# A change to a kernel

A Trainium2 kernel in raw Bass. Each change is traced through the code before it is run; then its result is given, and at the end why.

## The inputs

From the reference program:

~~~python
D_MODEL = 1024
BATCH = 1
SEQ = 512
DEPTH = 1
GRID_W = 64
HEAD_DIM_A = 128
N_Q_HEADS_A = 8
N_KV_HEADS_A = 2
ROPE_THETA = 10000.0
Q_BLOCK = 128
HEAD_DIM_B = 64
N_HEADS_PER_DIL = 4
DIL_PAIRS = ((128, 1), (512, 4), (2048, 16))
N_HEADS_B = N_HEADS_PER_DIL * len(DIL_PAIRS)
BAND_BLOCK = 64
N_REL_BUCKETS = 32
REL_MAX_DIST = 1024
D_FF = 4 * D_MODEL
D_PLE = 256
NORM_EPS = 1e-6
NEG_INF = -1e30
SPLIT_SIZES = (
    N_Q_HEADS_A * HEAD_DIM_A,
    N_KV_HEADS_A * HEAD_DIM_A,
    N_KV_HEADS_A * HEAD_DIM_A,
    N_HEADS_B * HEAD_DIM_B,
    N_HEADS_B * HEAD_DIM_B,
    N_HEADS_B * HEAD_DIM_B,
    D_MODEL,
    D_MODEL,
)
D_IN_PROJ = sum(SPLIT_SIZES)
MEM_LEN = 256
RET_HEADS = 4
RET_HEAD_DIM = 128
RET_WIDTH = RET_HEADS * RET_HEAD_DIM
DIFF_HEADS = 4
DIFF_HALF_DIM = 64
DIFF_V_DIM = 2 * DIFF_HALF_DIM
DIFF_WIDTH = DIFF_HEADS * DIFF_V_DIM
MIX_WIDTH = RET_WIDTH + DIFF_WIDTH
IN_COLS = 4 * RET_WIDTH + 3 * DIFF_WIDTH
MEM_HEADS = 4
D_FF_2 = 2816
EPS = 1e-6
def setup_inputs(seed=0):
    out = dict(first_inputs(seed))
    for name, value in second_inputs(seed + 1).items():
        if name != "x":
            out[name + "_2"] = value
    return out
def setup_inputs(seed=0):
    import zlib
    import numpy as np
    out = dict(_drawn_inputs(seed))
    spreads = {}
    factors = {'norm_mix_g': 6.079,
     'b_gate': 8.0,
     'q_norm_g': 8.0,
     'k_norm_g': 8.0,
     'norm_ple_g': 7.14,
     'norm_ffn1_2': 5.686,
     'ret_norm_2': 8.0,
     'diff_q_norm_2': 8.0,
     'diff_k_norm_2': 8.0,
     'diff_norm_2': 8.0,
     'norm_mem_q_2': 8.0,
     'norm_mem_kv_2': 8.0,
     'mem_q_norm_2': 8.0,
     'mem_k_norm_2': 8.0,
     'norm_ffn2_2': 8.0,
     'norm_out_2': 2.88}
    for name, (base, spread) in spreads.items():
        noise = np.random.default_rng([zlib.crc32(name.encode()), seed]).standard_normal(out[name].shape)
        drawn = base * np.exp(spread * noise) if base else spread * noise
        out[name] = __import__('jax').numpy.asarray(drawn.astype(out[name].dtype))
    for name, factor in factors.items():
        out[name] = (out[name] * factor).astype(out[name].dtype)
    return out
~~~

## The kernel

This version passes the check below. Parts that the changes do not touch are left out, as marked.

~~~python
import itertools
import math
import numpy as np
S = 512
DM = 1024
KT = DM // 128
MEM = 256
EPS = 1e-6
NEG = -1e30
LAM_INIT = 0.8 - 0.6
GAINS = ["norm_mix_g", "norm_mlp_g", "norm_ple_g", "final_norm_g", "norm_ffn1_2", "norm_mix_2",
         "norm_mem_q_2", "norm_mem_kv_2", "norm_ffn2_2", "norm_out_2"]
# ... lines 13 to 19 left out
NCOLS = _at
# ... lines 21 to 85 left out
    def mark(self, *events):
        self.count += self.by
        for event in events:
            EVENTS[event] = (self, self.count)
        return self.handle, self.by
# ... lines 91 to 93 left out
    def wait_ge(self, *events):
        for event in events:
            if event is None or self.dry:
                continue
            signal, value = EVENTS[alias.get(event, event)]
            if self.passed.get(signal, 0) < value:
                self.passed[signal] = value
                self.eng.wait_ge(signal.handle, value)
# ... lines 102 to 104 left out
    def then_inc(self, *args):
        return self
# ... lines 107 to 110 left out
        self.ap, self.after, self.free, self.slots, self.i = ap, after, ("free", name), None, 0
# ... lines 112 to 128 left out
    def take(self):
        i = self.free()[0][1]
        del self.idle[i]
        self.made[0] += 1
        use = Use((self.name, self.made[0]), self.slots[i], self.ends[i])
        use.i, use.slots, self.ends[i] = i, self, use.free
        return use
# ... lines 136 to 170 left out
PE, ACT, DVE, POOL = range(4)
# ... lines 172 to 179 left out
LENGTHS = {
# ... lines 181 to 186 left out
    "b_turn_lo": ((ACT, 1.2), (DVE, 1.4)), "b_pv": ((PE, 1.6),), "b_out": ((DVE, .7),), "b_done": ((ACT, .6), (DVE, .7)),
    "rope": ((DVE, .7), (ACT, 1.2)), "rope_turn": ((DVE, 2.1),), "rope_mean": ((PE, .4),), "rope_rms": ((ACT, .7), (DVE, .4)),
    "rope_add": ((DVE, .7),), "rope_out": ((ACT, .6), (DVE, .7)), "va": ((ACT, 1.6),), "va_lo": ((DVE, 1.8),),
    "a_s": ((PE, .7),), "a_max": ((DVE, .7), (ACT, .6)), "a_div": ((DVE, .15), (ACT, 1.22)), "a_div_v": ((DVE, 1.05),), "a_turn": ((PE, .44),), "a_split": ((ACT, .6), (DVE, .7)),
    "a_pv": ((PE, 2.7),), "a_out": ((ACT, .6), (DVE, .7)), "gz": ((DVE, .7),), "mix": ((ACT, 1.2), (DVE, 2.1)),
    "mix_lo": ((ACT, .6), (DVE, .7)), "add_x": ((DVE, .7),), "rows": ((ACT, .6),), "rows_lo": ((DVE, .75),),
    "relu": ((DVE, .7), (ACT, 1.2)), "act_lo": ((DVE, .7),), "silu": ((DVE, .7), (ACT, .6), (POOL, 1.4)), "swi": ((DVE, .7), (ACT, .6)),
    "p_rows": ((ACT, .6),), "ple": ((DVE, .7), (ACT, .6)), "ple_add": ((DVE, 1.4),), "two": ((DVE, 1.4), (ACT, 1.8), (DVE, 2.1)),
    "x_final": ((DVE, .75),), "df": ((DVE, .7), (ACT, .6)), "df_mean": ((PE, 1.27),), "df_rms": ((ACT, 1.8), (DVE, 1.4)),
    "df_out": ((DVE, .7),), "df_lo": ((ACT, .6), (DVE, .7)), "rf": ((DVE, .7),), "rf_lo": ((ACT, .6), (DVE, .7)), "rg": ((DVE, .7),),
    "dv": ((ACT, 1.6),), "dv_lo": ((DVE, 1.8),), "rv": ((DVE, 2.4), (ACT, 3.4)), "rv_lo": ((DVE, 1.4),), "silu_r": ((ACT, .6),),
    "hn": ((ACT, 1.2),), "hn_mean": ((PE, 1.27),), "hn_rms": ((ACT, 1.8), (DVE, 1.4)), "hn_out": ((DVE, 1.),), "hn_lo": ((ACT, .6), (DVE, .7)),
    "d_s": lambda j, i, *a: ((PE, .4 + .33 * i),), "d_map": lambda j, i, *a: ((DVE, .6 + .27 * i), (ACT, .6 + .2 * i)),
    "d_r": ((DVE, .4),), "d_scale": lambda j, i, *a: ((ACT, .3 + .1 * i),), "d_scale_v": lambda j, i, *a: ((DVE, .2 + .08 * i),), "d_sub": lambda j, i, *a: ((DVE, .27 + .14 * i),), "d_turn": lambda j, i, *a: ((PE, .11 + .11 * i),),
    "d_lo": lambda j, i, *a: ((ACT, .3 + .1 * i), (DVE, .3 + .13 * i)),
    "d_pv": ((PE, 1.8),), "r_s": lambda j, i, *a: ((PE, .68 - .17 * i),), "r_dec": lambda j, i, *a: ((DVE, .7 - .13 * i),),
    "r_lo": lambda j, i, *a: ((ACT, .6 - .1 * i), (DVE, .7 - .13 * i)), "r_pv": ((PE, 1.8),),
    "mem_rows": ((ACT, .4),), "mem_lo": ((DVE, .43),), "mk": ((DVE, .43), (ACT, .4)), "mk_mean": ((PE, 1.27),), "mk_rms": ((ACT, 1.2), (DVE, .9)),
    "mk_out": ((DVE, .9),), "mk_lo": ((ACT, .8), (DVE, .9)), "vm": ((ACT, .8),), "vm_lo": ((DVE, .9),), "mq": ((DVE, .7), (ACT, .6)),
# ... lines 206 to 212 stand in the diff
        self.hi, self.lo = (key, "h"), (key, "l")
class Panel:
    def __init__(self, i, off, spec, ops, use, n, first, blocks, low):
        self.i, self.off, self.spec, self.ops, self.use, self.n, self.first = i, off, spec, ops, use, n, first
        self.blocks, self.low, self.ncol = blocks, low, len(spec[3])
        self.width = spec[2] * self.ncol
        if i < 2:
            self.cuts = [slice(0, 256), slice(256, 512), slice(512, 1024)]
        elif low == "dma":
            self.cuts = [slice(0, self.width)]
        else:
            self.cuts = [slice(o, min(o + 512, self.width)) for o in range(0, self.width, 512)]
        self.done, self.landed = ("used", i), ("raw", i)
    def piece(self, k):
        return next(c for c, cut in enumerate(self.cuts) if k * self.ncol < cut.stop)
def build(nc, d):
# ... lines 229 to 236 left out
    O_W, O_G, O_U, O_T, O_R, O_S, O_K = 0, 32, 36, 40, 56, 60, 64
    O_X, O_A, O_B, O_C, O_D, O_E = 70, 86, 118, 150, 182, 214
# ... lines 239 to 241 left out
    ALL = Slots("bank", banks)
    FIL, JOB = (Slots("bank", banks, ids, ALL) for ids in (range(4), range(4, 8)))
    NW = 4
    wh_t = [at(f"wh{i}", [128, 1024], O_W + 8 * i, F32R) for i in range(NW)]
    wl_t = [at(f"wl{i}", [128, 1024], O_W + 8 * i + 4, F32R) for i in range(NW)]
    raw_t = [at(f"raw{i}", [128, 1024], O_W + 8 * i + 4) for i in range(NW)]
    T = Slots("tmp", [at(f"tmp{i}", [128, 512], o) for i, o in enumerate([O_T + 2 * i for i in range(6)] + [O_U, O_U + 2])])
    rsq_t = [at(f"rsq{i}", [128, 512], O_T + 12 + 2 * i) for i in range(2)]
# ... lines 250 to 254 left out
    cols_t = at("cols_sb", [128, NCOLS], O_K + 2.75)
# ... lines 256 to 258 left out
    mat_r = at("m1024r", [128, 128], O_K, F32R)[:, :]
# ... lines 260 to 276 left out
    HALF = slice(0, 256), slice(256, 512)
# ... lines 278 to 280 left out
    xs = x_t[:, :].rearrange("p (k n) -> p k n", k=KT)
    plan, panels, jobs = [], [], []
    clock = [0.0] * 4
    began = [0.0]
    orders = [[], [], []]
    taken = [[], [], []]
    def mark(*events):
        placed.update((event, began[0]) for event in events)
    def fit(engine, length):
        when = began[0]
        for start, end in taken[engine - 1]:
# ... lines 292 to 297 left out
    def put(name, *args):
        plan.append((name, args))
        lengths = LENGTHS.get(name, ())
        lengths = lengths(*args) if callable(lengths) else lengths
        first = {}
        for engine, length in lengths:
            if engine == PE:
                clock[PE] = began[0] = max(clock[PE], began[0]) + length
            else:
                when = fit(engine, length)
                first.setdefault(engine, when)
                began[0] = when + length
            began[0] += .1
        for engine in (ACT, DVE, POOL):
            orders[engine - 1].append((first.get(engine, began[0]), len(plan), name, args))
        mark((name,) + tuple(itertools.takewhile(lambda a: isinstance(a, int), args)))
        if args and isinstance(args[0], Panel):
            mark(("evicted", args[0].i))
        if args and isinstance(args[0], Norm):
            mark((name, args[0].key))
        if name in ("rows_lo", "act_lo", "hn_lo"):
            mark(*[("made", a.key) for a in args if isinstance(a, Tile)])
        for use in LAST_READ.get(name, lambda *args: ())(*args):
            use.slots.idle[use.i] = began[0]
    def spawn(job, after=0.0, rank=1):
# ... lines 323 to 339 left out
        began[0] = clock[PE]
# ... lines 341 to 349 left out
    def take(name, ks, n0, ops, use, n=512, ncol=128, first=True, blocks=None, low="vector"):
        ks = list(ks)
        cols = n0 if isinstance(n0, np.ndarray) else np.arange(n0, n0 + ncol)
        off = panels[-1].off + 128 * panels[-1].width if panels else 0
        panels.append(Panel(len(panels), off, (name, ks, len(ks), cols), ops, use, n, first, blocks, low))
        return panels[-1]
# ... lines 356 to 375 left out
    def side_by_side(specs, cut):
        ps = []
        for name, ks, n0, ops, ring, job in specs:
# ... lines 379 to 387 left out
    def panel(name, ks, n0, ops, ring, job=None, after=0, **kw):
# ... lines 389 to 403 left out
    class Norm:
# ... lines 405 to 408 left out
        def square(self, k, src, after, scale=None):
# ... lines 410 to 413 left out
        def add(self, k):
# ... lines 415 to 427 left out
    h1 = Tiles("h1", O_A, KT)
    n1 = Norm("n1", who="vector")
    QO, KO, VO, QB, KB_, VB, GA, GB = 0, 1024, 1280, 1536, 2304, 3072, 3840, 4864
# ... lines 431 to 441 left out
    OFFS = (0, NX0, NX0 + NX1)
# ... lines 443 to 472 left out
    def qk_local(pr, g, i):
        def job(p):
            yield [("rms", "n1"), (T, 1)]
            t = T.take()
            put("qkb", p, pr, g, i, t)
            yield
            put("qkb_lo", pr, g, i, t)
        return job
# ... lines 481 to 601 left out
    def mix(nb):
        def job(p):
            yield [("gz", 0, nb), ("gz", 1, nb)]
            put("mix", p, nb, zs[0, nb], zs[1, nb], ybs[nb])
            yield [mixed[nb].after]
            put("mix_lo", nb, zs[0, nb])
            mark(("made", mixed[nb].key))
# ... lines 609 to 624 stand in the diff
    put("load", 3)
    for k in range(KT):
        began[0] = 3 + 1.7 * k
        put("row1", k)
        if k in (0, 1, 3):
            for i in range(2):
                put("piece", i, (0, 1, None, 2)[k])
    for k in range(KT):
        clock[PE] = max(clock[PE], placed["row1", k]) + 1.36
        put("mm1", k)
        if k == 3:
            put("prep", 2, 0)
    put("prep", 2, 1)
    for i in (4,):
        put("load", i)
    put("prep", 3, 0)
    put("prep", 3, 1)
    for k in range(KT):
        began[0] = placed["row1", k]
# ... lines 644 to 693 left out
    for nb in range(6):
        gates(nb)
    for nb in range(KT):
# ... lines 697 to 704 left out
    def residual(scale, nb, then=None):
# ... lines 706 to 724 left out
    for nb in range(KT):
# ... lines 726 to 728 left out
        def __init__(self, tag, h, n_hidden, w2, scale, hidden, after, last=None):
# ... lines 730 to 816 left out
    for nb in range(KT):
# ... lines 818 to 827 left out
        n4b.bank = ALL.take()
# ... lines 829 to 833 left out
        for nb in range(KT):
# ... lines 835 to 867 left out
        after = F2
# ... lines 869 to 926 left out
    def tok_panel(name, n0, ops, job, blocks, low="vector"):
# ... lines 928 to 935 left out
    def head_norm(key, b, gain, dst, gate=None):
# ... lines 937 to 1015 left out
    def load_mem():
        yield [(MR, KT), (SA, 1)]
        mem_raw.extend(MR.take() for _ in range(KT))
        put("load_mem")
        began[0] = clock[PE] + 5
# ... lines 1021 to 1180 left out
    for nb in range(4):
# ... lines 1182 to 1187 left out
    for nb in range(4):
# ... lines 1189 to 1191 left out
    for nb in range(4):
# ... lines 1193 to 1196 left out
    for nb in range(4, KT):
# ... lines 1198 to 1200 left out
    last_bank, last_use, last_u, x_before = [], [], [], {}
    def last_sum(nb, now):
        yield [(T, 1), (SA, 0 if nb else 1)]
        nz.square(nb, x[nb], now)
        nz.add(nb)
        put("x_gain", nb)
    def last_halves(w2, ks, acts):
        idle((ALL, 8), (U, 1), (R, 1))
        ps = [take(w2, ks, 128 * nb, acts, [ALL.take(), ALL.take()]) for nb in range(KT - 3, KT)]
        sq = {}
        last_bank.extend(ALL.take() for _ in range(2))
        last_use.append(R.take())
        last_u.append(U.take())
        for nb in range(KT - 3, KT):
            x_before[nb] = x_now(nb)
        over = []
        def end(h):
# ... lines 1218 to 1228 stand in the diff
                idle((T, 1))
                put("mm_half", p.i, h)
                clock[PE] += 3 * p.spec[2] * .12
# ... lines 1232 to 1244 stand in the diff
    while jobs:
        beat()
        clock[PE] += .1
    landed, cast, added = ([Signal(f"{n}{i}", 16) for i in range(NW)] for n in ("landed", "cast", "added"))
    pieces = [[Signal(f"piece{i}_{c}", 16) for c in range(3)] for i in range(2)]
    loaded = {}
    def load_signal(name):
        if name not in loaded:
            loaded[name] = Signal("loaded_" + name, 16)
        return loaded[name]
    banked = Signal("banked")
    rounded, computed = Signal("rounded"), Signal("act_computed")
    rest_left, evicted = Signal("rest_left"), Signal("dve_computed")
    rest_left_g, summed = Signal("rest_left_g"), Signal("pool_computed")
    def source(p):
        return d["wts"][p.off:p.off + 128 * p.width].rearrange("(p n) -> p n", p=128)
    def tensor(e, gate):
# ... lines 1262 to 1273 left out
        def three(use, out, lh, ll, rh, rl, after_h=(), after_l=()):
# ... lines 1275 to 1324 left out
        def mean_mm(norm):
            use, n = norm.bank, norm.n
            gate.wait_ge((norm.key, "mean_h"), ("mat_r",))
            mm(use, use.ap[:, 0:n], mat_r, rsqr_t[0][:, 0:n])
            gate.wait_ge((norm.key, "mean_l"))
            mm(use, use.ap[:, 0:n], mat_r, rsqr_t[1][:, 0:n]).then_inc(*banked.mark((norm.key, "mean")))
        def table(bs):
            gate.wait_ge(("tables",))
            for n, gs in enumerate(((0,), (1, 2))):
                use = bs[n]
                for g in gs:
                    at_, cols = OFFS[g], NX1 if g else NX0
# ... lines 1337 to 1405 left out
        def rope_mean(key, s, use, j):
            gate.wait_ge((key, "sq"), ("mats",))
# ... lines 1408 to 1427 left out
        def feature_mean(key, s, use, m="m128"):
            gate.wait_ge((key, "sq"))
# ... lines 1430 to 1457 left out
        def ret_scores(j, i, use):
            q, k = feats["rq", j], feats["rk", j]
            n, qs_, ks = 512 - 128 * i, slice(128 * i, 512), slice(128 * i, 128 * i + 128)
# ... lines 1461 to 1463 left out
            mm(use, use.ap[:, 0:n], k.l[:, ks], q.h[:, qs_]).then_inc(*banked.mark(("r_s", j, i)))
# ... lines 1465 to 1494 left out
        def last_mean(h, t):
            use = last_bank[h]
            gate.wait_ge(("half_sum", h, 1))
            mm(use, use.ap[:, 0:256], mat_r.bitcast(F32), nz.sum.ap[:, HALF[h]])
            gate.wait_ge(("half_sq", KT - 1, h))
            mm(use, use.ap[:, 0:256], mat_r.bitcast(F32), t.ap[:, 0:256]).then_inc(*banked.mark(("last_mean", h), t.free))
        steps = {"warm": warm, "mm": panel_part, "mm1": first_two, "mm_half": token_half, "mean_mm": mean_mm, "table": table,
# ... lines 1502 to 1507 left out
        for name, args in plan:
            if name in steps:
                steps[name](*args)
    def scalar(e, gate):
# ... lines 1512 to 1517 left out
        def copy(out, in_, **kw):
            return e.activation(out, in_, FN.Copy, **kw)
        def square(out, in_, **kw):
            return e.activation(out, in_, FN.Square, **kw)
        def rsqrt(key, v, ln, y2):
            k = v.shape[0]
            tables(EXP)
            gate.wait_ge(("mats",))
            e.activation(ln, v, FN.Ln, bias=eps_c[0:k, :]).then_inc(*computed.mark((key, "ln")))
            gate.wait_ge((key, "ln"))
# ... lines 1528 to 1533 stand in the diff
            p = panels[i]
            gate.wait_ge(("raw", i, c))
            copy(wh_t[i][:, p.cuts[c]], raw_t[i][:, p.cuts[c]]).then_inc(*rounded.mark(("hi", i, c)))
        def prep(i, c):
            if i >= len(panels) or c >= len(panels[i].cuts):
                return
            p = panels[i]
            wh, wl = wh_t[i % NW][:, p.cuts[c]], wl_t[i % NW][:, p.cuts[c]]
# ... lines 1542 to 1544 left out
            else:
                gate.wait_ge(p.landed, ("used", i - NW) if i >= NW else None)
                copy(wh, raw_t[i % NW][:, p.cuts[c]]).then_inc(*rounded.mark(("hi", i, c)))
        def row1(k):
            gate.wait_ge(("x", k), ("cols",))
            copy(h1[k].h, x[k], scale=col("norm_mix_g", k)).then_inc(*computed.mark(h1[k].hi))
        def norm_square(norm, k, src, now, scale, t):
            gate.wait_ge(now, t.after)
            kw = {} if scale is None else {"scale": scale}
            square(t.ap[:, 0:norm.n], src, **kw).then_inc(*computed.mark((norm.key, "sq", k)))
        def round_mats():
            gate.wait_ge(("mats",))
            copy(mat_r, mat["m1024"]).then_inc(*computed.mark(("mat_r",)))
# ... lines 1558 to 1567 left out
        def local_v(pr, g, use, use2):
            gate.wait_ge(("vb_turn", pr, g), ("toe",))
            first = (0, 5, 9)[g]
# ... lines 1571 to 1609 left out
        def rope_in(p, key, gain, t, s, g):
            gate.wait_ge((key, "t"), g.after, s.after)
            copy(g.ap[:, :], t.ap[:, :], scale=col(gain)).then_inc(*computed.mark((key, "g")))
            square(s.ap[:, :], t.ap[:, :]).then_inc(*computed.mark((key, "sq")))
# ... lines 1614 to 1661 left out
        def relu(p, t, dst, norm):
            gate.wait_ge(("evicted", p.i))
            square(t.ap[:, :], t.ap[:, :]).then_inc(*computed.mark(("sqd", p.i)))
            gate.wait_ge(("sqd", p.i), dst.after)
            copy(dst.h, t.ap[:, :]).then_inc(*computed.mark(dst.hi))
        def silu(p, t, dst, norm):
            tables(SILU)
            gate.wait_ge(("evicted", p.i))
            e.activation(t.ap[:, :], t.ap[:, :], FN.Silu).then_inc(*computed.mark(("silu", p.i)))
# ... lines 1671 to 1715 left out
        def diff_in(p, key, t, s):
            gate.wait_ge(("evicted", p.i), s.after)
            square(s.ap[:, :], t.ap[:, :]).then_inc(*computed.mark((key, "sq")))
# ... lines 1719 to 1744 left out
        def head_norm_in(key, use, t, s):
            gate.wait_ge((key[0] + "_pv", key[1]), t.after, s.after)
            copy(t.ap[:, :], use.ap[:, :]).then_inc(*computed.mark((key, "t")))
            square(s.ap[:, :], use.ap[:, :]).then_inc(*computed.mark((key, "sq"), use.free))
# ... lines 1749 to 1751 left out
        def mem_key(p, j, i, t, s):
            gate.wait_ge(("evicted", p.i), s.after)
            square(s.ap[:, 0:MEM], t.ap[:, 0:MEM]).then_inc(*computed.mark(("mk_sq", j, i)))
# ... lines 1755 to 1767 left out
        def mem_query(p, j, i, t, s):
            gate.wait_ge(("evicted", p.i), s.after)
            square(s.ap[:, :], t.ap[:, :]).then_inc(*computed.mark(("mq_sq", j, i)))
# ... lines 1771 to 1797 left out
        def x_gain(nb):
            gate.wait_ge((nz.key, "sq", nb))
            copy(x[nb], x[nb], scale=col("norm_out_2", nb)).then_inc(*computed.mark(("xg", nb, 0), ("xg", nb, 1)))
        def half_x(p, nb, h, t):
            hs = x[nb][:, HALF[h]]
            gate.wait_ge(("half_x", nb, h), t.after)
            square(t.ap[:, 0:256], hs).then_inc(*computed.mark(("half_sq", nb, h)))
            if nb < KT - 1:
                gate.wait_ge(("half_sq", nb, h))
                copy(hs, hs, scale=col("norm_out_2", nb)).then_inc(*computed.mark(("xg", nb, h)))
        def last_r(h):
            use, hs = last_bank[h], HALF[h]
            out, ln, y2 = use.ap[:, 0:256], rsq_t[0][:, hs], rsq_t[1][:, hs]
            tables(EXP)
            gate.wait_ge(("last_mean", h), last_u[0].after)
            rsqrt(("last", h), out, ln, y2)
            gate.wait_ge((("last", h), "rms"))
            copy(use.ap[:, 256:512], last_use[0].ap[:, hs]).then_inc(*computed.mark(("last_r", h)))
# ... lines 1816 to 1822 stand in the diff
                 "a_div": head_div, "a_split": head_split, "a_out": head_out, "mix": mix, "mix_lo": mix_lo, "rows": rows, "relu": relu,
                 "silu": silu, "swi": swi, "p_rows": p_rows, "ple": ple, "two": two, "lambda": lambdas, "dv": dv, "rv": rv,
                 "silu_r": silu_r, "df": diff_in, "df_rms": feature_rms, "hn_rms": feature_rms,
                 "df_lo": lambda t, dst: lo_part(t, dst, (dst.key, "y")), "hn_lo": lambda t, dst: lo_part(t, dst, (dst.key, "y")),
                 "rf_lo": lambda t, dst: lo_part(t, dst, (dst.key, "t")), "d_map": diff_map, "d_scale": diff_scale, "d_lo": diff_lo, "r_lo": ret_lo,
                 "hn": head_norm_in, "mem_rows": mem_rows, "mk": mem_key, "mk_rms": key_rms, "mk_lo": key_lo, "vm": v_mem,
                 "mq": mem_query, "mq_lo": query_lo, "mq_rms": query_rms, "m_max": mem_max, "m_div": mem_div, "m_lo": mem_lo, "m_out": mem_out,
                 "x_gain": x_gain, "half_x": half_x, "last_r": last_r}
        for _, _, name, args in sorted(orders[ACT - 1], key=lambda entry: entry[:2]):
            if name in steps:
                steps[name](*args)
    def vector(e, gate):
# ... lines 1835 to 1838 left out
        def newton(key, v, out, ln, y2, *ends):
            gate.wait_ge((key, "y2"))
            e.scalar_tensor_tensor(y2, v, EPS, y2, ALU.add, ALU.mult).then_inc(*evicted.mark((key, "d1")))
            gate.wait_ge((key, "d1"))
            return e.scalar_tensor_tensor(out, y2, 3.0, ln, ALU.subtract, ALU.mult, reverse0=True)
        def start():
            e.memset(T.slots[0][:, 0:256], 0.0).then_inc(*evicted.mark(("zeroed",)))
        def piece(i, c):
            p = panels[i]
            gate.wait_ge(("hi", i, c))
            sub(wl_t[i][:, p.cuts[c]], raw_t[i][:, p.cuts[c]], wh_t[i][:, p.cuts[c]]).then_inc(*rest_left.mark(("lo", i, c)))
        def prep(i, c):
            if i >= len(panels) or c >= len(panels[i].cuts) or panels[i].low != "vector":
                return
            cut = panels[i].cuts[c]
            gate.wait_ge(("hi", i, c))
            sub(wl_t[i % NW][:, cut], raw_t[i % NW][:, cut], wh_t[i % NW][:, cut]).then_inc(*rest_left.mark(("lo", i, c)))
        def row1(k):
            gate.wait_ge(h1[k].hi)
            e.scalar_tensor_tensor(h1[k].l, x[k], col("norm_mix_g", k), h1[k].h.bitcast(F32), ALU.mult, ALU.subtract).then_inc(*evicted.mark(h1[k].lo))
        def norm_add(norm, k):
# ... lines 1860 to 1862 left out
            gate.wait_ge((norm.key, "sq", k), norm.sum.after if k == 1 else (norm.key, "sum", k - 1))
            first = norm.ts[0].ap[:, 0:norm.n] if k == 1 else s
            tt(s, first, t, ALU.add).then_inc(*evicted.mark((norm.key, "sum", k), norm.ts[k].free, norm.ts[0].free if k == 1 else None))
# ... lines 1866 to 1879 left out
        def table(bs):
            gate.wait_ge(("tables",))
            for n, (lo, hi) in enumerate(((0, NX0), (NX0, NHOT))):
                gate.wait_ge(("table", n))
                tt(tab_t[:, lo:hi], bs[n].ap[0:4, 0:hi - lo], mask_t[:, lo:hi], ALU.add).then_inc(*evicted.mark(("biased",), bs[n].free))
# ... lines 1885 to 1904 left out
        def local_v_lo(pr, g, use, use2):
            first = (0, 5, 9)[g]
# ... lines 1907 to 1912 left out
        def local_scores(pr, n, bs):
            q = pairs[pr]
            g, blks = GROUPS[n]
            for e_ in range(2):
# ... lines 1917 to 1919 left out
                if not pr:
                    gate.wait_ge(h1[KT - 1].lo, ("n1", "sum", KT - 1))
                if blks == (1, 2):
                    s = use.ap[:, :].rearrange("p (b k) -> p b k", b=2)
                    tt(g0[:, 1:3, :], s, bias0.unsqueeze(1).to_broadcast([128, 2, 256]), ALU.add).then_inc(*evicted.mark(("bb", pr, n, e_), use.free))
                    gate.wait_ge(("bb", pr, n, e_))
                    e.tensor_reduce(q.nm[:, e_, 0, 1:3], g0[:, 1:3, :], X, ALU.max, negate=True).then_inc(*evicted.mark(("bmax", pr, n, e_, 0)))
                elif blks == (0, 3):
                    p0_, p3 = g0[:, 0, 64:256], g0[:, 3, 0:192]
                    tt(p0_, use.ap[:, 0:192], bias0[:, 64:256], ALU.add).then_inc(*evicted.mark(("bb0", pr, e_)))
                    tt(p3, use.ap[:, 256:448], bias0[:, 0:192], ALU.add).then_inc(*evicted.mark(("bb3", pr, e_), use.free))
# ... lines 1931 to 1934 left out
                else:
                    bt = bias_t[g][:, (2 * pr + e_) * 128:(2 * pr + e_) * 128 + 128]
                    s = use.ap[:, :].rearrange("p (c k) -> p c k", c=4)
                    tt(g12[g], s, bt.unsqueeze(1).to_broadcast([128, 4, 128]), ALU.add).then_inc(*evicted.mark(("bb", pr, n, e_), use.free))
# ... lines 1939 to 1946 left out
        def lse_max(pr, use):
# ... lines 1948 to 1954 left out
            e.tensor_reduce(w[:, 0, :, :].rearrange("p e c -> p c e"), q.z_t.rearrange("p (c e b) -> p c e b", c=4, e=2), X, ALU.add).then_inc(*evicted.mark(("bw0", pr)))
# ... lines 1956 to 1962 left out
            tt(q.den, w[:, 0, :, :], w[:, 1, :, :], ALU.add).then_inc(*evicted.mark(("bd1", pr)))
            gate.wait_ge(("bd1", pr))
            tt(q.den, q.den, w[:, 2, :, :], ALU.add).then_inc(*evicted.mark(("bd2", pr)))
# ... lines 1966 to 2001 left out
        def local_out(pr, e_, n, use, o):
            if n:
                dst = o.ap[64 * e_:64 * e_ + 64, :]
                gate.wait_ge(("b_pv", pr, e_, n), ("b_out", pr, e_, 0))
                tt(dst, dst, use.ap[0:64, :], ALU.add).then_inc(*evicted.mark(("b_out", pr, e_, 1), use.free))
# ... lines 2007 to 2012 left out
        def rope_turn(key, t, s, g, u):
# ... lines 2014 to 2016 left out
            gate.wait_ge((key, "sq"))
            tt(t.ap[:, :], g.ap[:, :], cos, ALU.mult).then_inc(*evicted.mark((key, "c"), g.free))
        def rope_add(key, t, u, s, j, dst):
            gate.wait_ge((key, "c"))
            tt(t.ap[:, :], t.ap[:, :], u.ap[:, :], ALU.add).then_inc(*evicted.mark((key, "cu"), (key, "y"), u.free))
# ... lines 2022 to 2024 left out
        def rope_rms(key, s, use, j, u):
            if j is None:
                newton(key, use.ap[:, :], s.ap[:, :], rsq_t[0][:, :], rsq_t[1][:, :]).then_inc(*evicted.mark((key, "rms"), use.free, u.free))
                return
            o, t1, t2 = scale_a[j]
            newton(key, use.ap[:, 0:4], o, t1, t2).then_inc(*evicted.mark((key, "rms"), use.free))
# ... lines 2031 to 2071 left out
        def mix(p, nb, za, zb, small):
# ... lines 2073 to 2077 left out
            tt(za.ap[:, :], za.ap[:, :], zb.ap[:, :], ALU.add).then_inc(*evicted.mark(("mix", nb), zb.free))
# ... lines 2079 to 2098 left out
        def silu(p, t, dst, norm):
# ... lines 2100 to 2104 left out
        def fgg_mul():
            o0, o1 = COLS["final_norm_g"][0], COLS["norm_ffn1_2"][0]
            tt(fgg, cols_t[:, o0:o0 + KT], cols_t[:, o1:o1 + KT], ALU.mult).then_inc(*evicted.mark(("fgg",)))
# ... lines 2108 to 2110 left out
        def ple_add(p, nb, small, t, was, now):
# ... lines 2112 to 2114 left out
            tt(x[nb], x[nb], t.ap[:, :], ALU.add).then_inc(*evicted.mark(now, t.free))
        def two(na, nb_, n, t):
# ... lines 2117 to 2121 left out
            newton(n.key, t.ap[:, :], n.r.ap[:, :], rsq_t[0][:, :], rsq_t[1][:, :]).then_inc(*evicted.mark(("two_n",), t.free, nb_.u.free))
            gate.wait_ge(("two_n",))
            tt(n.r.ap[:, :], n.r.ap[:, :], na.r.ap[:, :], ALU.mult).then_inc(*evicted.mark((n.key, "rms")))
        def x_final(nb, was, now, norm):
            gate.wait_ge(was, ("n4a", "sq", nb), ("n4b", "sq", nb), h4[nb].lo)
            e.scalar_tensor_tensor(x[nb], x[nb], col("final_norm_g", nb), norm.r.ap[:, :], ALU.mult, ALU.mult).then_inc(*evicted.mark(now, ("x_final", nb)))
        def tab_constants():
# ... lines 2129 to 2131 left out
            tt(mgain, cols_t[:, oq:oq + 2], cols_t[:, ok:ok + 2], ALU.mult).then_inc(*evicted.mark(("gains",)))
            o = COLS["lam"][0]
            tt(lprod, cols_t[:, o:o + 4:2], cols_t[:, o + 1:o + 4:2], ALU.mult).then_inc(*evicted.mark(("lprod",)))
        def lambdas(use):
            gate.wait_ge(("lexp",))
            e.scalar_tensor_tensor(nlam, lexp[:, 1:2], -LAM_INIT, lexp[:, 0:1], ALU.add, ALU.subtract).then_inc(*evicted.mark(("lam",)))
# ... lines 2138 to 2145 left out
        def rv(p, c, t0, t1):
            gate.wait_ge(p.done, ("rcol", "n5"))
            for i in range(4):
                q2, n2 = rv_sums[c, i]
                src = p.use[i // 2].ap[:, 256 * (i % 2):256 * (i % 2) + 256]
                e.tensor_reduce(q2, src.rearrange("p (h c) -> p h c", h=2), X, ALU.add).then_inc(*evicted.mark(("rv_q", c, i)))
# ... lines 2152 to 2173 left out
        def feature_rms(key, s, use, u):
            newton(key, use.ap[:, :], s.ap[:, :], rsq_t[0][:, :], rsq_t[1][:, :]).then_inc(*evicted.mark((key, "rms"), use.free, u.free))
# ... lines 2176 to 2192 left out
        def diff_sub(j, i, P):
# ... lines 2194 to 2196 left out
            e.scalar_tensor_tensor(a0, a0, rc[:, 0:1], a1, ALU.mult, ALU.add).then_inc(*evicted.mark(("d_sub", j, i), P[1].free))
# ... lines 2198 to 2226 left out
        def key_rms(j, s, use, u):
            newton(("mk", j), use.ap[:, 0:MEM], s[0].ap[:, 0:MEM], rsq_t[0][:, 0:MEM], rsq_t[1][:, 0:MEM]).then_inc(*evicted.mark((("mk", j), "rms"), use.free, u.free))
# ... lines 2229 to 2242 left out
        def query_sum(j, s0, s1):
            gate.wait_ge(("mq_sq", j, 0), ("mq_sq", j, 1))
            tt(s0.ap[:, :], s0.ap[:, :], s1.ap[:, :], ALU.add).then_inc(*evicted.mark(("mq_sum", j), s1.free))
        def query_rms(j, use):
            o, t1, t2 = scale_m[j]
            newton(("mq", j), use.ap[:, 0:4], o, t1, t2).then_inc(*evicted.mark(("mq_rms", j), use.free))
# ... lines 2249 to 2273 left out
        def mem_out_lo(j, bs):
            for i, use in enumerate(bs):
# ... lines 2276 to 2278 left out
        def half_x(p, nb, h, t):
            hs = x[nb][:, HALF[h]]
            gate.wait_ge(("done", p.i, HALF[h].start), x_before[nb])
            e.scalar_tensor_tensor(hs, p.use[h].ap[:, 0:256], 0.5, hs, ALU.mult, ALU.add).then_inc(*evicted.mark(("half_x", nb, h), p.use[h].free))
        def half_sum(p, nb, h, t):
            if nb < KT - 1:
                acc, n = nz.sum.ap[:, HALF[h]], nb - (KT - 3)
                gate.wait_ge(("half_sq", nb, h), ("half_sum", h, 0) if n else (nz.key, "sum", KT - 4))
                tt(acc, acc, t.ap[:, 0:256], ALU.add).then_inc(*evicted.mark(("half_sum", h, n), t.free))
            else:
                hs = x[nb][:, HALF[h]]
                gate.wait_ge(("half_sq", nb, h))
                e.tensor_scalar(hs, hs, col("norm_out_2", nb), None, ALU.mult, ALU.bypass).then_inc(*evicted.mark(("xg", nb, h)))
        def last_r(h):
# ... lines 2293 to 2302 stand in the diff
        def spread(a, i):
            ap = a[:, :]
            return bass.AP(ap.tensor, a[:, 128 * i:128 * i + 1].offset, [list(ap.ap)[0], [384, i + 1], [1, 128]])
        steps = {"start": start, "piece": piece, "prep": prep, "prep_dma": prep, "row1": row1, "add": norm_add, "mean": mean, "rms": rms,
                 "rcol": rcolumns, "table": table, "qkb": local_qk, "qkb_lo": local_qk_lo, "vb": local_v, "vb_lo": local_v_lo,
# ... lines 2308 to 2311 left out
                 "rows_lo": rows_lo, "relu": relu, "act_lo": act_lo, "silu": silu, "swi": swi, "fgg": fgg_mul, "ple": ple,
# ... lines 2313 to 2321 left out
        for _, _, name, args in sorted(orders[DVE - 1], key=lambda entry: entry[:2]):
            if name in steps:
                steps[name](*args)
    def gpsimd(e, gate):
        def load_panel(i):
            if i < len(panels) and panels[i].low == "dma":
                p = panels[i]
                gate.wait_ge(("used", i - NW) if i >= NW else None)
                e.dma_start(wh_t[i % NW][:, 0:p.width], source(p)).then_inc(*cast[i % NW].mark(("hi", i, 0)))
        def prep(i, c):
            if i < len(panels) and panels[i].low == "dma" and c == 0:
                p = panels[i]
                gate.wait_ge(("minus", i))
                e.dma_start(wl_t[i % NW][:, 0:p.width], source(p), accum_op=ALU.add).then_inc(*added[i % NW].mark(("lo", i, 0)))
            if i >= len(panels) or c >= len(panels[i].cuts) or panels[i].low != "gpsimd":
                return
            cut = panels[i].cuts[c]
            gate.wait_ge(("hi", i, c))
            e.tensor_tensor(wl_t[i % NW][:, cut], raw_t[i % NW][:, cut], wh_t[i % NW][:, cut].bitcast(F32), ALU.subtract).then_inc(*rest_left_g.mark(("lo", i, c)))
        def norm_add(norm, k):
            if norm.who != "gpsimd" or k == 0:
                return
            s, t = norm.sum.ap[:, 0:norm.n], norm.ts[k].ap[:, 0:norm.n]
            gate.wait_ge((norm.key, "sq", k), norm.sum.after if k == 1 else (norm.key, "sum", k - 1))
            first = norm.ts[0].ap[:, 0:norm.n] if k == 1 else s
            e.tensor_tensor(s, first, t, ALU.add).then_inc(*summed.mark((norm.key, "sum", k), norm.ts[k].free, norm.ts[0].free if k == 1 else None))
        def silu(p, t, dst, norm):
            gate.wait_ge(("silu", p.i))
            e.tensor_tensor(t.ap[:, :], t.ap[:, :], norm.r.ap[:, :], ALU.mult).then_inc(*summed.mark(("silu_r", p.i)))
        def last_out(h):
            gate.wait_ge((("last", h), "rms"))
# ... lines 2353 to 2367 stand in the diff
        def load_piece(i, c):
            cut = panels[i].cuts[c]
            e.dma_start(raw_t[i][:, cut], source(panels[i])[:, cut]).then_inc(*pieces[i][c].mark(("raw", i, c)))
        def load_panel(i):
            if i >= len(panels) or panels[i].low == "dma":
                return
            p = panels[i]
            gate.wait_ge(("used", i - NW) if i >= NW else None)
            e.dma_start(raw_t[i % NW][:, 0:p.width], source(p)).then_inc(*landed[i % NW].mark(p.landed))
        def load_mats():
            load("mats", mats_t[:, :], d["mats"], ("mats",))
        def load_table():
            load("tables", relb_t[:, :], d["relb"])
            load("tables", hot_t[:, :], d["hot"])
            load("tables", mask_t[:, :], d["mask"], ("tables",))
        def spread_table():
            gate.wait_ge(("biased",))
            load("row", tab_d, tab_t[:, :].unsqueeze(1).to_broadcast([4, COPIES, NHOT]), ("row",))
        def toeplitz():
            gate.wait_ge(("row",))
            for g, wd in enumerate((256, 128, 128)):
                for hd in range(4):
                    src = bass.AP(tab_d.tensor, tab_d.offset + hd * COPIES * NHOT + OFFS[g] + 127, [[NHOT - GO, COPIES], [-1, GO], [1, wd]])
                    load("toe", bias_t[g][:, hd * wd:hd * wd + wd], src, ("toe",))
            load("sel", sel_t[:, :], d["sel"], ("sel",))
            load("rope", rope_t[:, :], d["rope"], ("rope",))
        def reload_x():
            gate.wait_ge(panels[way_out[0]].done)
            for k in range(KT):
                load(f"x{k}", x[k], d["xT"][128 * k:128 * k + 128, :], ("x", k, 0))
        def load_p(k, t):
            gate.wait_ge(t.after)
            load(f"p{k}", t.ap[:, :], d["pT"][128 * k:128 * k + 128, :], ("p", k))
        def load_tab(i):
            gate.wait_ge(tabs[i].after)
            load(f"tab{i % 2}", tabs[i].ap[:, :], d["ali" if i < 4 else "dec"][i % 4], ("tab", i))
        def load_mem():
# ... lines 2405 to 2422 stand in the diff
        for signal in signals:
            signal.count, signal.handle = 0, ctx.enter_context(nc.semaphore("s_" + signal.name))
        block = ctx.enter_context(nc.Block())
        block.sync(lambda e: sync(e, Gate(e, False)))
        block.scalar(lambda e: scalar(e, Gate(e, False)))
# ... lines 2428 to 2430 left out
    return [p.spec for p in panels]
def kernel(**inputs):
# ... lines 2433 to 2437 left out
    arrays["xT"] = np.ascontiguousarray(a["x"][0].T)
# ... lines 2439 to 2441 left out
    cols = np.zeros((128, NCOLS), np.float32)
# ... lines 2443 to 2458 left out
    d["yT"] = nc.dram_tensor("d_yT", (DM, S), f32, kind="ExternalOutput").ap()
    order = build(nc, d)
    wts, at = np.empty(NWTS, np.float32), 0
    for name, ks, nk, c in order:
# ... lines 2463 to 2471 left out
~~~

## The check

Each version is built for the chip and then run in the instruction-level simulator with its race detector on. The run must end, and the outputs must be finite and agree with the reference within bounds. A version can fail by a data race, a semaphore race, a deadlock, NaN or inf, wrong values, a read of memory that it has not written, or a refusal by the build. The simulator fills memory that was never written with NaN and refuses most reads of bytes that still belong to an earlier tile.

## Change 1, to the kernel above

~~~diff
--- before.py
+++ after.py
@@ -206,7 +206,7 @@
     "mq_lo": ((ACT, .6), (DVE, .7)), "mq_sum": ((DVE, .7),), "mq_mean": ((PE, .3),), "mq_rms": ((ACT, .7), (DVE, .4)),
     "m_s": ((PE, .75),), "m_max": ((DVE, .45), (ACT, .41)), "m_div": ((DVE, .15), (ACT, 1.64)), "m_div_v": ((DVE, 1.25),), "m_turn": ((PE, .44),), "m_lo": ((ACT, .6), (DVE, .7)),
     "m_pv": ((PE, 1.4),), "m_out": ((ACT, .6),), "m_out_lo": ((DVE, 1.4),), "x_gain": ((ACT, .6),), "half_x": ((DVE, .45), (ACT, .8)),
-    "half_sum": ((DVE, .45),), "last_mean": ((PE, 1.27),), "last_r": ((ACT, 1.2), (DVE, .9), (ACT, .4)), "last_out": ((DVE, 2.3),)}
+    "half_sum": ((DVE, .45),), "last_mean": ((PE, 1.27),), "last_r": ((ACT, 1.2), (DVE, .9), (ACT, .4)), "last_out": lambda h, k0, k1: ((DVE, .37 * (k1 - k0)),), "last_out_g": ((POOL, 2.2),)}
 class Tile:
     def __init__(self, h, l, key, after=None):
         self.h, self.l, self.key, self.after = h, l, key, after
@@ -609,16 +609,20 @@
         return job
     def w_in_panel(n0, job, after=0, **kw):
         panel("w_in", range(KT), n0, h1, FIL, job, after, **kw)
+    first = [(QB, qk_local(0, 0, 0)), (KB_, qk_local(0, 0, 1))]
+    p0, p1 = (take("w_in", range(KT), n0, h1, JOB.take()) for n0, _ in first)
+    put("load_cols")
+    put("load_x_a", (1,))
+    for i in range(2):
+        put("load_piece_a", i, 1)
     put("start")
     warm = ALL.take()
     put("warm", warm, T.take())
-    first = [(QB, qk_local(0, 0, 0)), (KB_, qk_local(0, 0, 1))]
-    p0, p1 = (take("w_in", range(KT), n0, h1, JOB.take()) for n0, _ in first)
-    for c, ks in enumerate(((0,), (1,), (2, 3))):
-        put("load_x", ks)
+    put("load_x", (0,))
+    for c, ks in ((0, (2, 3)), (2, (4, 5, 6, 7))):
         put("load_piece", 0, c)
         put("load_piece", 1, c)
-    put("load_x", (4, 5, 6, 7))
+        put("load_x", ks)
     put("load", 2)
     put("load_mats")
     put("load_table")
@@ -1218,11 +1222,17 @@
             began[0] = max(clock[PE], over[h])
             put("last_mean", h, sq[KT - 1, h])
             if h:
-                put("last_out", 0)
-                began[0] -= 2.4
+                last_out(0, 3, 5)
+                began[0] -= 1.
             put("last_r", h)
+            put("last_out_g", h)
             if h:
-                put("last_out", h)
+                last_out(1, 0, 2)
+                last_out(1, 2, 5)
+                put("store", 1, 5, 8)
+        def last_out(h, k0, k1):
+            put("last_out", h, k0, k1)
+            put("store", h, k0, k1)
         for h in range(2):
             for n, p in enumerate(ps):
                 nb = KT - 3 + n
@@ -1232,13 +1242,19 @@
                 if not h:
                     put("prep", p.i + 2, 0)
                     put("prep", p.i + 2, 1)
-                if h and not n:
-                    end(0)
                 sq[nb, h] = T.take()
                 began[0] = clock[PE]
                 put("half_x", p, nb, h, sq[nb, h])
-                put("half_sum", p, nb, h, sq[nb, h])
+                if (h, n) == (1, 1):
+                    last_out(0, 0, 3)
+                    put("store", 0, 5, 8)
+                else:
+                    if (h, n) == (1, 2):
+                        put("half_sum", ps[1], KT - 2, 1, sq[KT - 2, 1])
+                    put("half_sum", p, nb, h, sq[nb, h])
                 over[h:] = [began[0]]
+                if (h, n) == (1, 0):
+                    end(0)
                 beat()
         end(1)
     Ffn("f3", h7, 22, "ffn2_w2_2", 0.5, swiglu_hidden("ffn2_w1_2", "ffn2_w3_2", h7, n7), last_sum, last_halves)
@@ -1528,6 +1544,14 @@
             e.activation(ln, ln, FN.Exp, scale=-0.5, bias=lnh_c[0:k, :]).then_inc(*computed.mark((key, "exp")))
             gate.wait_ge((key, "exp"))
             square(y2, ln, scale=2.0).then_inc(*computed.mark((key, "y2")))
+        def load_cols():
+            e.dma_start(cols_t[:, :], d["cols"]).then_inc(*load_signal("cols").mark(("cols",)))
+        def load_x(ks):
+            for k in ks:
+                e.dma_start(x[k], d["xT"][128 * k:128 * k + 128, :]).then_inc(*load_signal(f"first_x{k}").mark(("x", k)))
+        def load_piece(i, c):
+            cut = panels[i].cuts[c]
+            e.dma_start(raw_t[i][:, cut], source(panels[i])[:, cut]).then_inc(*pieces[i][c].mark(("raw", i, c)))
         def start():
             tables(EXP)
         def piece(i, c):
@@ -1816,7 +1840,7 @@
         def spread(a, i):
             ap = a[:, :]
             return bass.AP(ap.tensor, a[:, 128 * i:128 * i + 1].offset, [list(ap.ap)[0], [384, i + 1], [1, 128]])
-        steps = {"start": start, "piece": piece, "prep": prep, "prep_dma": prep, "row1": row1, "square": norm_square, "mat_r": round_mats,
+        steps = {"load_cols": load_cols, "load_x_a": load_x, "load_piece_a": load_piece, "start": start, "piece": piece, "prep": prep, "prep_dma": prep, "row1": row1, "square": norm_square, "mat_r": round_mats,
                  "mean": mean, "rms": rms, "qkb_lo": local_qk_lo, "vb_lo": local_v, "bs_exp": local_exp, "lse": lse,
                  "lse_max": lse_max, "b_turn_lo": local_turn_lo, "b_out": local_out, "b_done": local_done,
                  "rope": rope_in, "rope_rms": rope_rms, "rope_out": rope_out, "va": v_full, "a_max": head_max,
@@ -2293,10 +2317,10 @@
             use, hs = last_bank[h], HALF[h]
             ins = newton(("last", h), use.ap[:, 0:256], last_use[0].ap[:, hs], rsq_t[0][:, hs], rsq_t[1][:, hs])
             ins.then_inc(*evicted.mark((("last", h), "rms")))
-        def last_out(h):
+        def last_out(h, k0, k1):
             r = last_bank[h].ap[:, 256:512]
             gate.wait_ge(("last_r", h))
-            for k in range(5):
+            for k in range(k0, k1):
                 gate.wait_ge(("xg", k, h))
                 ins = tt(xs[:, k, HALF[h]], xs[:, k, HALF[h]], r, ALU.mult)
                 ins.then_inc(*evicted.mark(("y", k, h)))
@@ -2353,15 +2377,13 @@
             for k in range(5, KT):
                 gate.wait_ge(("xg", k, h))
                 e.tensor_tensor(xs[:, k, HALF[h]], xs[:, k, HALF[h]], last_use[0].ap[:, HALF[h]], ALU.mult).then_inc(*summed.mark(("y", k, h)))
-        steps = {"load": load_panel, "load_dma": load_panel, "prep": prep, "prep_dma": prep, "add": norm_add, "silu": silu, "last_out": last_out}
+        steps = {"load": load_panel, "load_dma": load_panel, "prep": prep, "prep_dma": prep, "add": norm_add, "silu": silu, "last_out_g": last_out}
         for _, _, name, args in sorted(orders[POOL - 1], key=lambda entry: entry[:2]):
             if name in steps:
                 steps[name](*args)
     def sync(e, gate):
         def load(name, out, in_, *events):
             e.dma_start(out, in_).then_inc(*load_signal(name).mark(*events))
-        def start():
-            load("cols", cols_t[:, :], d["cols"], ("cols",))
         def load_x(ks):
             for k in ks:
                 load(f"x{k}", x[k], d["xT"][128 * k:128 * k + 128, :], ("x", k))
@@ -2405,18 +2427,17 @@
             for k, m in enumerate(mem_raw):
                 gate.wait_ge(m.after)
                 load(f"mem{k}", m.ap[:, :], d["memT"][128 * k:128 * k + 128, :], ("memx", k))
-        def last_out(h):
-            for k0, k1 in ((0, 2), (2, 5), (5, 8)):
-                gate.wait_ge(*[("y", k, h) for k in range(k0, k1)])
-                load(f"out{h}{k0}", d["yT"][128 * k0:128 * k1, HALF[h]].rearrange("(k p) n -> p k n", p=128), xs[:, k0:k1, HALF[h]], ("out", h, k0))
-        steps = {"start": start, "load_x": load_x, "load_piece": load_piece, "load": load_panel, "load_dma": load_panel, "load_mats": load_mats,
+        def store(h, k0, k1):
+            gate.wait_ge(*[("y", k, h) for k in range(k0, k1)])
+            load(f"out{h}{k0}", d["yT"][128 * k0:128 * k1, HALF[h]].rearrange("(k p) n -> p k n", p=128), xs[:, k0:k1, HALF[h]], ("out", h, k0))
+        steps = {"load_x": load_x, "load_piece": load_piece, "load": load_panel, "load_dma": load_panel, "load_mats": load_mats,
                  "load_table": load_table, "spread": spread_table, "toeplitz": toeplitz, "reload_x": reload_x, "load_p": load_p, "load_tab": load_tab,
-                 "load_mem": load_mem, "last_out": last_out}
+                 "load_mem": load_mem, "store": store}
         for name, args in plan:
             if name in steps:
                 steps[name](*args)
         for h in range(2):
-            gate.wait_ge(*[("out", h, k0) for k0 in (0, 2, 5)])
+            gate.wait_ge(*[("out", h, k0) for k0 in (0, 5, 2 if h else 3)])
     for program in (sync, scalar, vector, tensor, gpsimd):
         program(Dry(), Gate(None, True))
     with ExitStack() as ctx:
~~~

### Trace

1. The diff, hunk by hunk:
 - `LENGTHS`: "last_out" becomes a lambda of `(h, k0, k1)`; "last_out_g" is a new POOL entry.
 - Prologue: two `JOB.take()` move above `warm = ALL.take()`; cols, x[1] and piece 1 of panels 0 and 1 get new plan names; the sync loads are reordered.
 - `end(h)`: `last_out` is cut into ranges with "store" steps and a separate "last_out_g".
 - Half loop: `end(0)` moves behind the first half-1 block, and `half_sum` of (6,1) is put one trip later.
 - Scalar: new `load_cols`, `load_x`, `load_piece`, which are DMA starts, and three names in `steps`.
 - Vector: `last_out(h, k0, k1)` loops `range(k0, k1)`.
 - Gpsimd: its `last_out` is keyed "last_out_g".
 - Sync: `start` and `last_out` go, `store` comes, and the final wait names change.

2. Prologue coverage. Sync now issues x[0]; pieces (0,0) and (1,0); x[2], x[3]; pieces (0,2) and (1,2); x[4] to x[7]. Scalar issues cols, x[1], and pieces (0,1) and (1,1). Together that is x 0 to 7 once each and pieces 0, 1, 2 of both panels once each. Nothing is lost or doubled.

3. Does scalar reach these DMAs before it waits on them? Scalar runs `sorted(orders[ACT - 1], ...)` by time, then plan index. The four new puts have no length, so each takes `began[0]`, which starts at 0.0, with the lowest plan indices. They precede "start", `piece` and `row1`. They carry no wait, and their targets have no earlier user in the printed code. `row1(1)` waits `("x", 1), ("cols",)` and `piece(i, 1)` waits `("raw", i, 1)`; the new functions mark exactly these events. The Trainium skill (DMA page) says ACT can issue plain HWDGE copies; nothing here casts, as `raw_t` carries no F32R and `source` is float32.

4. Can two queues increment one semaphore? Scalar marks x[1] on `first_x1`, while sync's `reload_x` uses `x1`. Each therefore has one issuing engine, and `x1` now counts only the reload, value 16. `pieces[i][1]` receives one DMA, from scalar alone. "cols" also receives one. The SBUF write of the reload to x[1] follows `panels[way_out[0]].done`, a PE event downstream of `row1`. Waits look events up in `EVENTS`, so consumers follow the new signal.

5. Slot order. JOB draws from banks 4 to 7 and ALL from all of them; moving the takes can change numbers, but `take` deletes the idle entry and links `after` to the previous use. The sharing between rings is in left-out lines. `warm` takes T first in both versions, so the memset of `T.slots[0]` still precedes the first T use as before.

6. The tail, run by hand. h=0: nb 5, 6, 7 each get `half_x` and `half_sum`. h=1, n=0: mm_half, `half_x(5,1)`, `half_sum(5,1)`, then `end(0)`: last_mean, last_r, last_out_g(0). n=1: `half_x(6,1)`, `last_out(0,0,3)`, store(0,0,3), store(0,5,8). n=2: `half_x(7,1)`, `half_sum(6,1)`, `half_sum(7,1)`. Then `end(1)`: last_mean(1), `last_out(0,3,5)` and its store, last_r(1), last_out_g(1), `last_out(1,0,2)`, `(1,2,5)`, their stores, store(1,5,8).

7. Could DVE reach `last_out(0,0,3)` before its own newton for `last_r(0)`? That would hang, since it waits `("last_r", 0)`, which ACT issues after `(("last", 0), "rms")`. With PE at c before last_mean, last_mean ends at c+1.27, ACT's last_r begins near c+1.37, and newton near c+2.67. The next trip adds `3 * p.spec[2] * .12`; a half-panel fits 1024 columns, so at most 8 k-tiles. Taking 6 as a low plausible count gives 2.16: `half_x(6,1)` starts near c+3.43 and `last_out` near c+4.88. It also needs a gap of 1.11 against newton's .9, so any gap it finds after newton's earliest time would have served newton first. Only heavy ACT delay could invert them, and the printed tail has none.

8. ACT's blocking inside `last_r(0)`: does anything DVE must run before newton need a later ACT step? `half_sum(5,1)`, near c+1.45, needs ACT's `half_sq(5,1)` at c+.55, before last_r at c+1.37. `half_x(6,1)` on DVE needs PE only, and PE issues last_mean(0) before that mm_half. The chain has no cycle.

9. The deferred `half_sum(6,1)`. It waits `half_sq(6,1)` and `("half_sum", 1, 0)`, both placed earlier; `half_sum(7,1)` and PE's last_mean(1) come after. `end(1)` starts at `over[1]`, the end of the last half_sum. Subtracting 1 moves ACT's last_r(1) to about .06 before last_mean's nominal end, but still after `half_x(7,1)` on ACT, and its real wait is on the event. Newton(1) sits 1.3 later, behind the half sums.

10. Does T run short, with sq[7,0] held longer and sq[6,1] deferred? At most three of these are live among 8 slots, and `idle((T, 1))` precedes each take. Fresh takes wait `t.after`.

11. Stores against writers. Store(0,0,3) waits y 0..2, store(0,3,5) y 3..4, both from vector; store(0,5,8) waits y 5..7 from POOL. While they read half 0, DVE and ACT write half 1 of x[6] and x[7]: disjoint bytes. POOL's last_out_g(0) waits `xg` for 5 to 7, all raised in the h=0 trips. POOL reads only SBUF (`last_use`), so the PSUM restriction is not met.

12. Bank sharing: last_bank[0] gets PE, then ACT's Ln, DVE's newton, ACT's copy into 256:512, then DVE reads, each behind an event. PE's later last_mean(1) writes last_bank[1]. The Trainium skill (PSUM page) faults concurrent accesses to one bank and quadrant; none appear here.

13. Names: sync's final wait uses k0 0, 5, 3 for h=0 and 0, 5, 2 for h=1, matching the six stores. `end` calls `last_out`, defined before the loop. `LAST_READ` and part of vector's `steps` are left out; nothing printed shows a clash with three arguments.

14. Forecast: no certain fault was found. The riskiest new access is DVE's early `last_out(0,0,3)`, closed by `gate.wait_ge(("last_r", h))` and by its later scheduled time than newton. The remaining doubt is scheduling in the left-out lines.

Verdict before the run: it passes the check (chance of passing: 85 in 100).

### Result

The version passed the check. It also gave the right result on a Trainium2 chip.

## Why change 1 passed

A near version failed with a data race:

~~~text
PsumBankConflict: PSUM bank conflict (core 0): Activation READ(bank5) and the earlier DVE READ(bank5) both use PSUM bank 5, partitions 0-31, and nothing orders them: the earlier instruction is DVE instruction #1893 and engine Activation is only synchronized with DVE instructions through #1889.
Prior Instruction I-7775 : DVE TensorTensor out=[dt.float32@x_sb_81_set+1024:[[4096, 128], [1, 256]]] in=[dt.float32@x_sb_81_set+1024:[[4096, 128], [1, 256]], dt.float32@bank5_set+256:[[512, 128], [1, 256]]] op=AluOpType.mult  update:S[s_dve_computed]++1
[cut]
~~~

From that version to this one:

~~~diff
--- before.py
+++ after.py
@@ -1229,7 +1229,6 @@
             if h:
                 last_out(1, 0, 2)
-                last_out(1, 2, 4)
-                last_out(1, 4, 6)
-                put("store", 1, 6, 8)
+                last_out(1, 2, 5)
+                put("store", 1, 5, 8)
         def last_out(h, k0, k1):
             put("last_out", h, k0, k1)
@@ -1838,5 +1837,5 @@
             rsqrt(("last", h), out, ln, y2)
             gate.wait_ge((("last", h), "rms"))
-            copy(last_use[0].ap[:, hs], use.ap[:, 256:512]).then_inc(*computed.mark(("last_r", h)))
+            copy(use.ap[:, 256:512], last_use[0].ap[:, hs]).then_inc(*computed.mark(("last_r", h)))
         def spread(a, i):
             ap = a[:, :]
@@ -2317,9 +2316,9 @@
         def last_r(h):
             use, hs = last_bank[h], HALF[h]
-            ins = newton(("last", h), use.ap[:, 0:256], use.ap[:, 256:512], rsq_t[0][:, hs], rsq_t[1][:, hs])
+            ins = newton(("last", h), use.ap[:, 0:256], last_use[0].ap[:, hs], rsq_t[0][:, hs], rsq_t[1][:, hs])
             ins.then_inc(*evicted.mark((("last", h), "rms")))
         def last_out(h, k0, k1):
             r = last_bank[h].ap[:, 256:512]
-            gate.wait_ge((("last", h), "rms"))
+            gate.wait_ge(("last_r", h))
             for k in range(k0, k1):
                 gate.wait_ge(("xg", k, h))
@@ -2375,6 +2374,6 @@
             e.tensor_tensor(t.ap[:, :], t.ap[:, :], norm.r.ap[:, :], ALU.mult).then_inc(*summed.mark(("silu_r", p.i)))
         def last_out(h):
-            gate.wait_ge(("last_r", h))
-            for k in range(6 if h else 5, KT):
+            gate.wait_ge((("last", h), "rms"))
+            for k in range(5, KT):
                 gate.wait_ge(("xg", k, h))
                 e.tensor_tensor(xs[:, k, HALF[h]], xs[:, k, HALF[h]], last_use[0].ap[:, HALF[h]], ALU.mult).then_inc(*summed.mark(("y", k, h)))
@@ -2439,5 +2438,5 @@
                 steps[name](*args)
         for h in range(2):
-            gate.wait_ge(*[("out", h, k0) for k0 in ((0, 2, 4, 6) if h else (0, 3, 5))])
+            gate.wait_ge(*[("out", h, k0) for k0 in (0, 5, 2 if h else 3)])
     for program in (sync, scalar, vector, tensor, gpsimd):
         program(Dry(), Gate(None, True))
~~~

The tightest place is `last_bank[h]` in the tail, which PE, ACT and DVE all use. Here `newton` writes its result to SBUF, `last_use[0].ap[:, hs]`. ACT waits `gate.wait_ge((("last", h), "rms"))`, copies into `use.ap[:, 256:512]` and marks `("last_r", h)`. Vector's `last_out` reads that half only after `gate.wait_ge(("last_r", h))`. So ACT's last access to the bank precedes DVE's multiplies.

The near version reversed the copy: `newton` wrote the PSUM half, ACT read it, and `last_out` waited only for `(("last", h), "rms")`. ACT and DVE then read one bank with nothing ordering them. The message shows this. DVE instruction #1893 is the `mult` at `x_sb_81_set+1024`, which is k = 2 of half 0, reading `bank5_set+256`, while ACT is synchronized only through #1889. The Activation side is cut; it is likely ACT's copy in `last_r(0)`.

The rule comes from the message, and the Trainium skill's PSUM page agrees: two engines on one bank and quadrant collide, reads against reads included. At the start of the kernel, the split of loads is closed by the waits on `first_x1` and on the piece signals, each of which receives one DMA.

The trace in hindsight. The forecast was right. Step 12 decided it: it follows the bank through Ln, newton, ACT's copy and the DVE reads, "each behind an event"; step 14 names the wait that closes it. Recounted: 3·6·.12 = 2.16, 1.27 + 2.16 = 3.43, 3·.37 = 1.11, and 1.27 − 1.21 = .06 all stand. Step 7 rested on a guess, 6 k-tiles, and on the left-out part of `fit`; step 5 rested on left-out ring code, and steps 10 and 13 on the left-out `LAST_READ`. The result settles these doubts for this build: slot order, the order of newton before `last_out`, and the three-argument calls.

To carry over. When work on a PSUM bank is split or moved between ScalarE and VectorE, list every access of both engines to that bank, reads included, and check that a semaphore wait orders each pair.
